# A change to a kernel

A Trainium2 kernel in raw Bass. Each change is traced through the code before it is run; then its result is given, and at the end why.

## The inputs

From the reference program:

~~~python
D_MODEL = 1024
BATCH = 1
SEQ = 256
DEPTH = 1
DEC_BATCH = 8
DEC_SEQ = 1
PAST_LEN = 2048
PAGE_SIZE = 128
D_CONV = D_MODEL
CONV_W = 3
D_SSM = D_MODEL
SSM_H = 16
SSM_GROUPS = D_SSM // SSM_H
STATE_N = 64
DT_MIN = 0.001
DT_MAX = 0.1
N_EXPERTS = 64
TOP_K = 8
N_ROUTE_GROUPS = 8
TOPK_GROUPS = 4
D_EXPERT = 256
D_SHARED = 256
ROUTED_SCALE = 2.5
LN_EPS = 1e-5
ALPHA = (2.0 * DEPTH) ** 0.25
BETA = (8.0 * DEPTH) ** -0.25
D_IN = 3 * D_CONV + D_SSM + 2 * D_MODEL
kernel_name = "hybrid_shortconv_s5_moe_decode_step"
F32 = jnp.float32
~~~

The reference program's inputs, by name, type and shape:

~~~text
x_prompt: float32 [1, 256, 1024]
x_sample: float32 [8, 1, 1024]
state_conv: float32 [1, 8, 2, 1024]
state_ssm_re: float32 [1, 8, 64, 64]
state_ssm_im: float32 [1, 8, 64, 64]
w_in: float32 [1, 1024, 6144]
b_in: float32 [1, 6144]
conv_w: float32 [1, 3, 1024]
w_conv_out: float32 [1, 1024, 1024]
a_re: float32 [1, 64, 64]
a_im: float32 [1, 64, 64]
log_dt: float32 [1, 64]
ssm_b_re: float32 [1, 64, 64, 16]
ssm_b_im: float32 [1, 64, 64, 16]
ssm_c_re: float32 [1, 64, 16, 64]
ssm_c_im: float32 [1, 64, 16, 64]
ssm_d: float32 [1, 1024]
w_glu: float32 [1, 1024, 1024]
b_glu: float32 [1, 1024]
w_ssm_out: float32 [1, 1024, 1024]
w_o: float32 [1, 1024, 1024]
ln1_g: float32 [1, 1024]
ln1_b: float32 [1, 1024]
w_router: float32 [1, 1024, 64]
router_bias: float32 [1, 64]
w_gate: float32 [1, 64, 1024, 256]
w_up: float32 [1, 64, 1024, 256]
w_down: float32 [1, 64, 256, 1024]
ws_gate: float32 [1, 1024, 256]
ws_up: float32 [1, 1024, 256]
ws_down: float32 [1, 256, 1024]
ln2_g: float32 [1, 1024]
ln2_b: float32 [1, 1024]
~~~

## The kernel

This version passes the check below. Parts that the changes do not touch are left out, as marked.

~~~python
from contextlib import ExitStack
import numpy as np
import concourse.bass as bass
from concourse import mybir
ALU = mybir.AluOpType
ACT = mybir.ActivationFunctionType
AX = mybir.AxisListType
F32 = mybir.dt.float32
I32 = mybir.dt.int32
BF16 = mybir.dt.bfloat16
F32R = mybir.dt.float32r
P = 128
D = 1024
KC = D // P
LP = 256
NS = 8
T = LP + NS
G, H, N = 64, 16, 64
NT = G * N // P
PB = P // 32
SEG = 64
NSEG = LP // SEG
SS = NS // NSEG
ROW = SEG + SS
HC = KC // 2
E = 64
F = 256
FC = F // P
TOPK, RG, TOPG = 8, 8, 4
EG = E // RG
ROUTED_SCALE = 2.5
EPS = 1e-5
ALPHA = 2.0 ** 0.25
TC = 3
US, CG, XC, BG, GA, GB, CONV, GLU, SSM, OUT = (i * KC for i in range(10))
STRIPS = 10 * KC
RING = 4
UNIT = 2
UNITS = NT // UNIT
TURN_AT = 6
X_FROM = CG + 4
Y_FIRST = 6
Y_AFTER = {51: (0, Y_FIRST), 55: (Y_FIRST, KC)}
GELU_AFTER = [52, 52, 53, 53, 54, 54, 55, 55]
X_PARTS = 4
V_BIN = 0
V_BGLU = V_BIN + 6 * KC
V_CW = V_BGLU + KC
V_D = V_CW + 3 * KC
V_LN = V_D + KC
V_ARE = V_LN + 4 * KC
V_AIM = V_ARE + NT
V_LDT = V_AIM + NT
V_RB = V_LDT + NT
NV = V_RB + E
EXP_C = [1.0 / 5040, 1.0 / 720, 1.0 / 120, 1.0 / 24, 1.0 / 6, 0.5, 1.0, 1.0]
LN2_HI, LN2_LO = 0.693359375, -2.12194440e-4
PI2_A, PI2_B, PI2_C = 6.28125, 1.9350051879882812e-03, 3.0199159819567e-07
MAGIC = 12582912.0
GONE = -1e30
class Steps:
    def __init__(self, eng, sem):
        self.eng, self.sem, self.n = eng, sem, 0
    def did(self, ins):
        ins.then_inc(self.sem, 1)
        self.n += 1
        return self.n
    def settle(self):
        self.eng.wait_ge(self.sem, self.n)
def build(nc, x_t, w_front, vecs, b_sm, c_sm, h0, conv_state, w_router, w_gu, w_dn,
          o_y, o_conv_p, o_conv_s, o_ssm_p, o_ssm_s):
    with ExitStack() as ctx:
        def sb(name, shape, dt=F32):
            return ctx.enter_context(nc.sbuf_tensor(name, shape, dt))
        def sem(name):
            return ctx.enter_context(nc.semaphore(name))
        def carve(flat, *shapes):
            at, out = 0, []
            for shape in shapes:
                n = int(np.prod(shape))
                names = "abcd"[:len(shape)]
                v = flat[:, at:at + n].rearrange(f"p ({' '.join(names)}) -> p {' '.join(names)}", **{m: k for m, k in zip(names, shape)})
                out.append(v)
                at += n
            assert at <= flat.shape[1], (at, flat.shape)
            return out
        SL = 64
        SLOTS = 4
        PAIRS = E // 2
        BIG = float(1 << 20)
        GU_BANK = 0
        CHUNK_BANKS = (1, 7, 2, 3, 4, 5, 1, 7)
        ADDED_FIRST = 3
        EARLY_HALVES = 4
        LAST_ROWS = 6
        BIAS_AFTER = 5
        MEAN_BANK, SQUARE_BANK = (4, 2), (5, 6)
        SHARED_BANKS = (7, 4, 5, 1)
        TOTAL_BANK = 3
        LAST_BANKS = (3, 6, 1, 7, 0, 5, 4, 3)
        vec = sb("vec", [P, NV])
# ... lines 102 to 109 left out
        rounds = sb("rounds", [P, 2], I32)
# ... lines 111 to 136 left out
        top8, cmp, before, scores_t = carve(x_rows, (TC, RG, 8), (TC, RG, RG), (RG, RG), (2 * P,))
# ... lines 138 to 141 left out
        SLOT_PAIRS = ((4, 5), (0, 1), (2, 3))
        DOWN_PAIRS = ((4, 5), (0, 1), (2, 3), (7, 5), (0, 1), (2, 3))
        gu = [gu_ring[:, i] for i in range(SLOTS)] + [gu_4, gu_5]
        dn = [dn_ring[:, i] for i in range(SLOTS)] + [dn_4, dn_5, dn_6, dn_7]
# ... lines 146 to 148 left out
        S, = carve(s_flat.bitcast(BF16), (2, TC, 2 * SL))
        pk, = carve(pk_flat.bitcast(BF16), (TC, E))
        wr_g = y_flat[:, D:D + KC * E].rearrange("p (k e) -> p k e", k=KC)
        HT = T - P
# ... lines 153 to 155 left out
        meta, dest, gain, row_sum, gain_sum, mean_gain, row_bias, dn_sums = carve(sml[:].rearrange("p a t -> p (a t)"), (2, 2), (2, 1), (2, 1), (2, 1), (1,), (1,), (1,), (FC, 2))
        r_, x1, sq = xcb[:], cgb[:], us[:]
        acc = x1
        POOL_SQUARES = 4
        strip_sums, weight_sum = (sml[:].rearrange("p a t -> p (a t)")[:, a:b] for a, b in ((0, KC * KC), (2 * NT, 2 * NT + KC)))
        tok = [P, P, NS]
        x_dram = nc.dram_tensor("x_rows_dram", [T, D], F32, kind="Internal").ap()
# ... lines 163 to 165 left out
        psum = ctx.enter_context(nc.psum_tensor("banks", [P, 8, 512], F32))
        X_BANKS = (psum[:, 0:2], psum[:, 2:4], psum[:, 4:6])
# ... lines 168 to 236 left out
        shared_silu = sem("shared_silu")
        shared_h = sem("shared_h")
        shared_dn = sem("shared_dn")
        shared_used = sem("shared_used")
        gu_in = [[sem(f"gu_slot{i}_half{h}_loaded") for h in range(2)] for i in range(6)]
        dn_in = [sem(f"dn_slot{i}_loaded") for i in range(8)]
        gu_last_rows = [sem(f"last_gu{j}_last_rows_loaded") for j in range(2)]
        dn_last_rows = [sem(f"last_dn{j}_last_rows_loaded") for j in range(2)]
        dve_idx = sem("dve_idx")
        shifted = sem("positions_shifted")
        select_ready = sem("select_ready")
        selected = sem("selected")
        idx_ready = sem("idx_ready")
# ... lines 250 to 253 left out
        gu_done = sem("gu_done")
        silu_done = sem("silu_done")
        hx_ready = sem("hx_ready")
        dn_done = sem("dn_done")
        gain_ready = sem("gain_ready")
        first_term = sem("first_term_ready")
        y_split = sem("y_split")
        last_dn = sem("last_dn_half_done")
        last_rows = sem("last_rows_ready")
        channels_summed = sem("channels_summed")
        rows_summed = sem("last_but_one_rows_summed")
        rows_read = sem("last_but_one_rows_read")
        sum_centered = sem("sum_centered")
        row_means = sem("last_row_means_ready")
        dn_summed = [sem(f"last_dn_row_sums{f}_ready") for f in range(FC)]
# ... lines 269 to 276 left out
        added = sem("added")
        y_ready = sem("y_ready")
        stored = sem("stored")
        def over_segments(table, k):
            return table[:, UNIT * k:UNIT * k + UNIT].rearrange("p (o t) s -> p o t s", o=1).broadcast_to([P, NSEG, UNIT, SEG])
        def by_segments(ap):
            return ap.rearrange("p t (g s) -> p g t s", s=SEG)
        def half_prod(k, i):
            return (prod, prod_odd)[k // 2 % 2][:, k % 2, i].rearrange("p (g t s) -> p g t s", t=UNIT, s=SEG)
        def sine_product(c, u, r):
            return prod[:, c % 2, 2 * u + r].rearrange("p (g t s) -> p g t s", t=UNIT, s=SEG)
        def prompt_part(r, k):
            return xt[:, r, :, UNIT * k:UNIT * k + UNIT, 0:SEG]
        def samples(ap):
            return ap.rearrange("p t (g i) -> p g t i", i=SS)
        def strip_count(n):
            return 16 * (n // RING + (0 if n % RING < 2 else 1))
        with nc.Block() as block:
            PER_TURN = 6
            TURNS = (PAIRS - 2) // PER_TURN
            MORE = (6, 5, 5, 6)
            MOST = TURNS + sum(MORE)
            assert 2 + PER_TURN * TURNS == PAIRS and len(MORE) == T // SL
            def n_turns(eng):
                eng.wait_ge(lists_ready, 1)
                return eng.value_load(rounds[0:1, 0:1], min_val=TURNS, max_val=MOST)
            QUARTERS = 4
            SHARED_AT = (None, (0, 1), (2,), (3,), (4,), (5,), (6, 7))
            @block.sync
            def _(sp):
# ... lines 307 to 320 left out
                def load_gu(s, w, halves=range(2)):
                    for h in halves:
                        sp.dma_start(gu[s][:, HC * h:HC * h + HC], w[:, HC * 2 * F * h:HC * 2 * F * (h + 1)]).then_inc(gu_in[s][h], 16)
                parts = [("gu", 2, 0), ("dn", 2, 0), ("gu", 3, 1), ("dn", 3, 1), ("gu", 0, 4), ("dn", 4, 2), ("gu", 4, 2), ("dn", 5, 3), ("gu", E, 3), ("dn", E, 6)]
                pieces = [(kind, e, s, h) for kind, e, s in parts for h in range(2 if kind == "gu" else 1)]
                for n in range(RING, STRIPS):
# ... lines 327 to 341 left out
                    if n > GLU + 2 and (len(pieces) > 1 or n == STRIPS - 1):
# ... lines 343 to 347 left out
                        else:
                            sp.dma_start(dn[s], w_dn[e]).then_inc(dn_in[s], 16)
                sp.wait_ge(strips_done, STRIPS)
                sp.wait_ge(weights_summed, KC)
                load_gu(5, w_gu[1])
                sp.dma_start(dn[4], w_dn[0]).then_inc(dn_in[4], 16)
                sp.wait_ge(stat_out, 2)
                sp.dma_start(dn[5], w_dn[1]).then_inc(dn_in[5], 16)
                sp.wait_ge(x1_scaled, KC)
                sp.dma_start(dn[7], w_dn[6]).then_inc(dn_in[7], 16)
                for c in range(TC):
                    sp.wait_ge(xrow_ready, c + 1)
# ... lines 360 to 362 left out
                load_gu(3, w_gu[5], [0])
                sp.wait_ge(shared_gu, 2 * FC)
                load_gu(3, w_gu[5], [1])
                def gu_rows(e, first, end):
                    return w_gu[bass.ds(e, 1), :, 2 * F * first:2 * F * end].rearrange("o p f -> (o p) f")
                def last_refill(it, slots, downs, experts):
                    for j, (s, e) in enumerate(zip(slots, experts)):
                        if j == 0:
                            sp.wait_ge(gu_mid, it + 1)
                        sp.dma_start(gu[s][:, 0:HC], gu_rows(e, 0, HC)).then_inc(gu_in[s][0], 16)
                    sp.wait_ge(gu_done, it + 1)
                    for s, e in zip(slots, experts):
                        sp.dma_start(gu[s][:, HC:LAST_ROWS], gu_rows(e, HC, LAST_ROWS)).then_inc(gu_in[s][1], 16)
                    for j, (s, e) in enumerate(zip(slots, experts)):
                        sp.dma_start(gu[s][:, LAST_ROWS:KC], gu_rows(e, LAST_ROWS, KC)).then_inc(gu_last_rows[j], 16)
                    sp.wait_ge(dn_done, it + 1)
                    for s, e in zip(downs, experts):
                        sp.dma_start(dn[s][:, 0], w_dn[bass.ds(e, 1), :, 0:D].rearrange("o p f -> (o p) f")).then_inc(dn_in[s], 16)
                    for j, (s, e) in enumerate(zip(downs, experts)):
                        sp.dma_start(dn[s][:, 1], w_dn[bass.ds(e, 1), :, D:2 * D].rearrange("o p f -> (o p) f")).then_inc(dn_last_rows[j], 16)
                def refill(it, slots, downs, experts, halves=False):
                    if halves:
                        for h, through in enumerate((gu_mid, gu_done)):
                            sp.wait_ge(through, it + 1)
                            for s, e in zip(slots, experts):
                                sp.dma_start(gu[s][:, HC * h:HC * h + HC], w_gu[bass.ds(e, 1), :, HC * 2 * F * h:HC * 2 * F * (h + 1)].rearrange("o p f -> (o p) f")).then_inc(gu_in[s][h], 16)
                    else:
                        sp.wait_ge(gu_done, it + 1)
                        for s, e in zip(slots, experts):
                            sp.dma_start(gu[s], w_gu[bass.ds(e, 1)].rearrange("o p f -> (o p) f")).then_inc(gu_in[s][1], 16)
                    sp.wait_ge(dn_done, it + 1)
                    for s, e in zip(downs, experts):
                        if s is not None:
                            sp.dma_start(dn[s], w_dn[bass.ds(e, 1)].rearrange("o p f -> (o p) f")).then_inc(dn_in[s], 16)
                sp.wait_ge(lists_ready, 1)
                refills = sp.value_load(rounds[0:1, 1:2], min_val=TURNS - 1, max_val=MOST - 1)
                for it in range(5):
                    refill(it, SLOT_PAIRS[it % 3], DOWN_PAIRS[(it + 3) % 6] if it else (None, 5), [2 * it + 6, 2 * it + 7], halves=it < EARLY_HALVES)
                def turn_of_refills(q, last):
                    for k in range(5, 5 + PER_TURN):
                        args = (q * PER_TURN + k, SLOT_PAIRS[k % 3], DOWN_PAIRS[(k + 3) % 6], [(q * (2 * PER_TURN) + (2 * k + 6 + j)) % E for j in range(2)])
                        if last and k == 4 + PER_TURN:
                            last_refill(*args)
                        else:
                            refill(*args, halves=last and k == 3 + PER_TURN)
                whole_turns = sp.snap(refills - 1)
                with sp.Fori(0, whole_turns) as q:
                    turn_of_refills(q, False)
                turn_of_refills(whole_turns, True)
                for h in range(KC // 2):
                    sp.wait_ge(y_ready, 2 * h + 2)
# ... lines 414 to 467 left out
                def gather(u):
                    pool.sem_inc(rows_moved, 1)
                    pool.indirect_dma_start(x_rows, None, x_dram, bass.IndirectOffsetOnAxis(ap=idx[:, u:u + 1], axis=0),
                                            bounds_check=last_x, oob_is_err=False).then_inc(gathered[u], 16)
# ... lines 472 to 477 left out
                def gather_next(it, u):
                    pool.wait_ge(idx_ready, it + 3)
                    pool.wait_ge(turned, it + 2)
                    gather(u)
# ... lines 482 to 499 left out
            def _(act):
# ... lines 501 to 505 left out
                def projected(n, out, func):
                    act.wait_ge(strips_done, n + 1)
                    act.activation(out[:, n % KC], psum[:, 6 + n % 2, 0:T], func,
                                   bias=vec[:, V_BIN + n:V_BIN + n + 1]).then_inc(bank_free[n % 2], 1)
# ... lines 510 to 527 left out
                def gelu(c):
                    act.wait_ge(y_used, c + 1)
                    act.activation(us[:, c], us[:, c], ACT.Gelu_apprx_tanh).then_inc(z_ready, 1)
# ... lines 531 to 541 left out
                def squares(nth, src):
                    if nth == 0:
                        act.activation(sml[0:1, 22, 0:1], ones[0:1, 0:1], ACT.Abs_reciprocal_sqrt)
                    for n in range(KC):
                        act.wait_ge(centered, nth * KC + n + 1)
                        act.activation(sq[:, n], src[:, n], ACT.Square).then_inc(squared, 1)
                    act.wait_ge(eps_ready, 1)
                    act.wait_ge(stat_out, 2 * nth + 2)
                    act.activation(mu[:, 1], psum[:, SQUARE_BANK[nth], 0:T], ACT.Abs_reciprocal_sqrt, bias=eps, scale=1.0 / D).then_inc(std_ready, 1)
# ... lines 551 to 561 left out
                for c in range(TC):
                    act.wait_ge(xrow_turned, c + 1)
                    act.activation(xrow[c][0:tok[c]], psum[0:tok[c], 2 * (c % 2):2 * (c % 2) + 2].rearrange("p b f -> p (b f)"), ACT.Copy).then_inc(xrow_ready, 1)
                act.wait_ge(picks_ready, 1)
                act.activation(x_rows.rearrange("p (k m) -> p k m", m=P), ones[:].rearrange("p (o m) -> p o m", o=1).broadcast_to([P, KC, P]),
                               ACT.Copy, scale=0.0).then_inc(gathers_cleared, 1)
                turns = n_turns(act)
                def rows_in(it):
                    act.wait_ge(turned, it)
                    act.activation(xg.rearrange("p (b k) s -> p b (k s)", b=2), psum[:, 2:4], ACT.Copy).then_inc(xg_ready, 1)
                rows_in(1)
                for f in range(FC):
                    act.wait_ge(shared_gu, f + 1)
                    act.activation(sil[:, f], psum[:, SHARED_BANKS[f], 0:T], ACT.Silu).then_inc(shared_silu, 1)
                act.wait_ge(shared_gu, 2 * FC)
                act.wait_ge(x1_ready, KC)
                for n in range(KC):
                    act.activation(acc[:, n], x1[:, n], ACT.Copy, scale=ALPHA).then_inc(acc_ready, 1)
                def visit(it, u, first=False, last=False):
                    if last:
                        for j in range(2):
                            act.wait_ge(dn_in[DOWN_PAIRS[1][j]], turns * 32 + 16)
                            act.activation(sq[:].rearrange("p k t -> p (k t)")[:, j * D:j * D + D], dn[DOWN_PAIRS[1][j]][:, 0], ACT.Copy, accum_out=dn_sums[:, 0, j:j + 1]).then_inc(dn_summed[0], 1)
                    act.wait_ge(gu_done, it + 1)
                    if first:
                        act.wait_ge(shared_h, FC)
                    else:
                        act.wait_ge(hx_ready, it)
                    act.activation(sil_sl, psum[:, GU_BANK, 0:F], ACT.Silu).then_inc(silu_done, 1)
                    act.wait_ge(h_turned, it + 1)
                    act.activation(hT_sl.rearrange("p f s -> p (f s)"), psum[:, GU_BANK, 0:FC * 2 * SL], ACT.Copy).then_inc(hT_ready, 1)
                    if not last:
                        rows_in(it + 2)
                    if last:
                        act.wait_ge(gain_ready, it + 1)
                        act.activation(sml[0:1, 22, 0:1], ones[0:1, 0:1], ACT.Abs_reciprocal_sqrt)
                        act.wait_ge(row_means, 1)
                        for q in range(QUARTERS):
                            act.wait_ge(last_dn, 1 + q // 2)
                            cols = slice(D // QUARTERS * q, D // QUARTERS * (q + 1))
                            act.activation(y_rest[:, cols], psum[:, 4 + q // 2, D // QUARTERS * (q % 2):D // QUARTERS * (q % 2 + 1)], ACT.Identity,
                                           bias=row_bias, scale=gain[:, u]).then_inc(last_rows, 1)
                        return
                    act.wait_ge(dn_done, it + 1)
                    act.wait_ge(gain_ready, it + 1)
                    act.activation(y_pair[:, 0], psum[:, 4:6].rearrange("p b f -> p (b f)"), ACT.Copy, scale=gain[:, u]).then_inc(first_term, 1)
                visit(0, 0, first=True)
                with act.Fori(0, turns) as q:
# ... lines 610 to 617 left out
            def _(dve):
                st = Steps(dve, dve_own)
                def do(ins):
                    st.did(ins)
                    st.settle()
                V = vec
                a_re, a_im, ldt = (V[:, c:c + NT] for c in (V_ARE, V_AIM, V_LDT))
                S_ = [sml[:, i] for i in range(24)]
                dt_, ard, aid, mag, lr, li, fr, fi = S_[0:8]
                sin_, cos_, t0, t1, t2, t3 = S_[8:14]
                def exp(out, x):
                    do(dve.tensor_scalar(t0, x, 1.4426950408889634, MAGIC, ALU.mult, ALU.add))
                    do(dve.tensor_scalar(t0, t0, -MAGIC, None, ALU.add))
                    do(dve.tensor_scalar(t0, t0, -126.0, 127.0, ALU.max, ALU.min))
                    do(dve.scalar_tensor_tensor(t1, t0, -LN2_HI, x, ALU.mult, ALU.add))
                    do(dve.scalar_tensor_tensor(t1, t0, -LN2_LO, t1, ALU.mult, ALU.add))
                    do(dve.tensor_scalar(t2, t1, EXP_C[0], None, ALU.mult))
                    for c in EXP_C[1:-1]:
                        do(dve.scalar_tensor_tensor(t2, t2, c, t1, ALU.add, ALU.mult))
                    do(dve.tensor_scalar(t3.bitcast(I32), t0, 127.0, 8388608.0, ALU.add, ALU.mult))
                    do(dve.scalar_tensor_tensor(out, t2, EXP_C[-1], t3, ALU.add, ALU.mult))
# ... lines 639 to 669 left out
                def wide(v, m):
                    return v.rearrange("p (t o) -> p t o", o=1).broadcast_to([P, NT, m])
# ... lines 672 to 765 left out
                def turned_forward(k):
                    ct, sn = over_segments(cosT, k), over_segments(sinT, k)
                    g_re, g_im = prompt_part(0, k), prompt_part(1, k)
                    c = UNIT * k // PB
                    u = k % (PB // UNIT)
                    st.did(dve.tensor_tensor(sine_product(c, u, 0), g_im, sn, ALU.mult))
                    do(dve.tensor_tensor(sine_product(c, u, 1), g_re, sn, ALU.mult))
                    st.did(dve.tensor_tensor(g_re, g_re, ct, ALU.mult))
                    do(dve.tensor_tensor(g_im, g_im, ct, ALU.mult))
                    dve.tensor_tensor(g_re, g_re, sine_product(c, u, 0), ALU.subtract)
                    dve.tensor_tensor(g_im, g_im, sine_product(c, u, 1), ALU.add).then_inc(rot_done, 1)
                def skip_added(c):
                    dve.wait_ge(y_ready_ssm, c + 1)
                    y = psum[:, c % Y_FIRST, 0:T].rearrange("p (g s) -> p g s", s=ROW)
                    u_p = us[:, c, 0:LP].rearrange("p (g s) -> p g s", s=SEG)
                    u_s = us[:, c, LP:T].rearrange("p (g i) -> p g i", i=SS)
                    skip = V[:, V_D + c:V_D + c + 1]
                    dve.scalar_tensor_tensor(u_p, u_p, skip, y[:, :, 0:SEG], ALU.mult, ALU.add)
                    dve.scalar_tensor_tensor(u_s, u_s, skip, y[:, :, SEG:ROW], ALU.mult, ALU.add).then_inc(y_used, 1)
# ... lines 785 to 790 left out
                    def cw(k, n):
                        return V[:, V_CW + k * KC + n:V_CW + k * KC + n + 1]
# ... lines 793 to 826 left out
                def sum_weights(n):
                    dve.wait_ge(slot_loaded[n % RING], strip_count(n))
                    dve.tensor_reduce(strip_sums.rearrange("p (n k) -> p n k", n=KC)[:, n - OUT], ring[:, n % RING], AX.X, ALU.add).then_inc(weights_summed, 1)
                def sum_inputs(first, end):
                    for k in range(first, end):
                        do(dve.scalar_tensor_tensor(mu[:, 2], bgb[:, k], weight_sum[:, k:k + 1], mu[:, 2], ALU.mult, ALU.add))
                def residual(n):
                    dve.wait_ge(strips_done, n + 1)
                    dve.scalar_tensor_tensor(xcb[:, n % KC], xT[:, n % KC], ALPHA, psum[:, 6 + n % 2, 0:T], ALU.mult, ALU.add).then_inc(bank_free[n % 2], 1)
# ... lines 836 to 859 left out
                def center(nth, src, n):
                    dve.wait_ge(stat_out, 2 * nth + 1)
                    dve.scalar_tensor_tensor(src[:, n], psum[:, MEAN_BANK[nth], 0:T], -1.0 / D, src[:, n], ALU.mult, ALU.add).then_inc(centered, 1)
                def deviation(nth):
                    dve.wait_ge(centered, KC * (nth + 1))
                    dve.wait_ge(std_ready, nth + 1)
                    do(dve.scalar_tensor_tensor(mu[:, 2], psum[:, SQUARE_BANK[nth], 0:T], D * EPS, mu[:, 1], ALU.add, ALU.mult))
                    do(dve.scalar_tensor_tensor(mu[:, 2], mu[:, 2], -0.5 / D, mu[:, 1], ALU.mult, ALU.mult))
                    do(dve.scalar_tensor_tensor(mu[:, 0], mu[:, 2], 1.5, mu[:, 1], ALU.add, ALU.mult))
# ... lines 869 to 924 left out
                def select(u, pair, nth):
                    p2 = pos[:, :, bass.ds(pair * 2, 2)]
                    dve.tensor_tensor(S[:, u].rearrange("p c (j s) -> p c j s", j=2),
                                      iota[:, u].rearrange("p (c j s) -> p c j s", c=1, j=1).broadcast_to([P, TC, 2, SL]),
                                      p2.rearrange("p c (j s) -> p c j s", s=1).broadcast_to([P, TC, 2, SL]), ALU.is_equal).then_inc(select_ready, 1)
                    dve.wait_ge(select_ready, nth)
                    dve.tensor_scalar(p2, p2, -float(SL), None, ALU.add).then_inc(shifted, 1)
                def number(u, base):
                    dve.wait_ge(dve_idx, base + 2)
                    dve.tensor_scalar(dest[:, u], meta[:, u, 1:2], 0.0, BIG, ALU.is_equal, ALU.mult).then_inc(dve_idx, 1)
                    dve.wait_ge(dve_idx, base + 3)
                    dve.scalar_tensor_tensor(idx[:, u:u + 1], meta[:, u, 1:2], -1.0, dest[:, u], ALU.add, ALU.add).then_inc(idx_ready, 1)
                def indices(u, base):
                    for j in range(2):
                        h = slice(SL * j, SL * j + SL)
                        dve.tensor_reduce(meta[h, u], psum[h, 6, 6 * j:6 * j + 6].rearrange("p (q v) -> p q v", q=2), AX.X, ALU.add).then_inc(dve_idx, 1)
                    number(u, base)
# ... lines 942 to 967 left out
                for u in range(2):
                    dve.wait_ge(weights_out, u + 1)
                    for j in range(2):
                        h = slice(SL * j, SL * j + SL)
                        dve.tensor_reduce(meta[h, u, 0:1], psum[h, 6, 3 * j:3 * j + 3], AX.X, ALU.add).then_inc(weights_read, 1)
                for f in range(FC):
                    dve.wait_ge(shared_silu, f + 1)
                    dve.wait_ge(shared_gu, FC + f + 1)
                    dve.tensor_tensor(hT[:, f], sil[:, f], psum[:, SHARED_BANKS[FC + f], 0:T], ALU.mult).then_inc(shared_h, 1)
                turns = n_turns(dve)
                dve.wait_ge(numbers_ready, 1)
                dve.wait_ge(rows_stored, 16 * TC)
                dve.wait_ge(weights_read, 4)
                def add(n, first, bank):
                    dve.wait_ge(combined, first + (n + 1))
                    dve.tensor_tensor(acc[:, n], acc[:, n], psum[:, bank, 0:T], ALU.add).then_inc(added, 1)
                def sum_last_rows(j):
                    dve.wait_ge(dn_last_rows[j], 16)
                    dve.tensor_reduce(dn_sums[:, 1, j:j + 1], dn[DOWN_PAIRS[1][j]][:, 1], AX.X, ALU.add).then_inc(dn_summed[1], 1)
                def visit(it, u, before=None, last=False):
                    if last:
                        dve.wait_ge(dn_done, it)
                        dve.tensor_reduce(row_sum[:, 0], psum[:, 4:6].rearrange("p b f -> p (b f)"), AX.X, ALU.add).then_inc(rows_read, 1)
                    dve.wait_ge(idx_ready, it + 1)
                    dve.tensor_scalar(sw_last if last else sw[:, u], token_no, meta[:, u, 1:2], None, ALU.is_equal).then_inc(sw_ready, 1)
                    dve.tensor_copy(gain[:, u], meta[:, u, 0:1]).then_inc(gain_ready, 1)
                    if not last:
                        dve.wait_ge(selected, it + 1)
                        dve.wait_ge(shifted, it + 2)
                        select(u, (it + 2) % PAIRS, it + 3)
                    if last:
                        dve.wait_ge(channels_summed, 3)
                        dve.wait_ge(rows_read, 1)
                        do(dve.tensor_tensor(gain_sum, row_sum[:, 0], gain[:, 1 - u], ALU.mult))
                        dve.scalar_tensor_tensor(both_sums, sw[:, 1 - u], gain_sum, channel_sum, ALU.mult, ALU.add).then_inc(rows_summed, 1)
                        dve.wait_ge(gain_ready, it + 1)
                        do(dve.tensor_scalar(mean_gain, gain[:, u], -1.0 / D, None, ALU.mult))
                    if before is not None:
                        dve.wait_ge(added, before + 1)
                        for n in range(KC if last else ADDED_FIRST):
                            add(n, before, CHUNK_BANKS[n])
                    if last:
                        sum_last_rows(0)
                    dve.wait_ge(silu_done, it + 1)
                    dve.tensor_tensor(h_sl, sil_sl, psum[:, GU_BANK, F:2 * F], ALU.mult).then_inc(hx_ready, 1)
                    if before is not None and not last:
                        for n in range(ADDED_FIRST, KC):
                            add(n, before, CHUNK_BANKS[n])
                    if not last:
                        dve.wait_ge(selected, it + 3)
                        dve.wait_ge(turned, it + 1)
                        dve.wait_ge(sw_ready, it + 1)
                        dve.wait_ge(gain_ready, it + 1)
                        indices(u, it * 3 + 6)
                    if last:
                        sum_last_rows(1)
                        return
                    dve.wait_ge(first_term, it + 1)
                    dve.scalar_tensor_tensor(y_pair[:, 1], psum[:, 4:6].rearrange("p b f -> p (b f)"), gain[:, u], y_pair[:, 0], ALU.mult, ALU.subtract).then_inc(y_split, 1)
                visit(0, 0)
                dve.wait_ge(acc_ready, KC)
                dve.sem_inc(added, 1)
                with dve.Fori(0, turns) as q:
                    for k in range(1, 1 + PER_TURN):
                        visit(q * PER_TURN + k, k % 2, before=q * (PER_TURN * KC) + KC * (k - 1))
                visit(turns * PER_TURN + 1, 1, before=turns * (PER_TURN * KC), last=True)
                last = dve.snap(turns * (PER_TURN * KC) + KC)
                dve.wait_ge(added, last + 1)
                dve.wait_ge(stat_out, 3)
                for n in range(KC):
                    dve.scalar_tensor_tensor(acc[:, n], psum[:, MEAN_BANK[1], 0:T], -1.0 / D, acc[:, n], ALU.mult, ALU.add).then_inc(sum_centered, 1)
# ... lines 1039 to 1049 left out
            def _(pe):
                def strip(n, rhs, rhs_ready=None, between=None):
# ... lines 1052 to 1054 left out
                    for k in range(KC):
# ... lines 1056 to 1059 left out
                        if n == 1 and k % HC == 0:
                            pe.wait_ge(second_strip[k // HC], 16)
                        ins = pe.matmul(psum[:, 6 + n % 2, 0:T], ring[:, n % RING, k], rhs[:, k], start=(k == 0), stop=(k == KC - 1))
                        if k == KC - 1:
# ... lines 1064 to 1066 left out
                def state_inputs(c, r):
                    nth = 4 * c + 2 * r
                    if r == 0:
                        pe.wait_ge(bank_free[c % 2], c // 2 + 1)
                    if nth > 1:
                        pe.wait_ge(bx_used, nth - 1)
                    for i in range(PB):
                        rows = slice(32 * i, 32 * i + 32)
                        ins = pe.matmul(X_BANKS[(nth + i // UNIT) % 3][:, i % UNIT, 0:T], bT[rows, r, c, :], us[rows, c, :], start=True, stop=True)
                        if i % UNIT == UNIT - 1:
                            ins.then_inc(bx_ready, 1)
                def outputs(c):
                    pe.wait_ge(rot_done, PB // UNIT * (c + 1))
                    if c >= Y_FIRST:
                        pe.wait_ge(y_used, c - Y_FIRST + 1)
                    y = psum[:, c % Y_FIRST, 0:T]
                    for r in range(2):
                        for i in range(PB):
                            ins = pe.matmul(y[32 * i:32 * i + 32], cS[:, r, PB * c + i], xt[:, r, :, PB * c + i], start=(r == 0), stop=(r == 1))
                    ins.then_inc(y_ready_ssm, 1)
                def keep_warm(n, bank):
                    for _ in range(n):
                        pe.matmul(psum[:, bank, 0:P], ident[:], ident[:], start=True, stop=True)
# ... lines 1090 to 1101 left out
                    def inputs_between(k, n=n):
                        if k % HC == HC - 1:
                            state_inputs(n - X_FROM, k // HC)
# ... lines 1105 to 1122 left out
                def logits(first, end):
                    for k in range(first, end):
                        pe.wait_ge(centered, k + 1)
                        for half, tokens in enumerate((slice(0, HT), slice(P, T))):
                            ins = pe.matmul(psum[E * half:E * half + E, 0, 0:HT], wr_g[:, k], r_[:, k, tokens], start=(k == 0), stop=(k == KC - 1))
                    return ins
# ... lines 1129 to 1140 left out
                def turn_scores():
                    pe.wait_ge(scores_ready, 1)
                    for c, (half, at) in enumerate(((0, 0), (1, 0), (1, P))):
                        rows = slice(E * half, E * half + E)
                        ins = pe.transpose(scores_in[:, c], scores_t[rows, at:at + P], ident[rows, rows])
                    ins.then_inc(scores_turned, 1)
                def shared_in(f, first, end):
                    for k in range(first, end):
                        ins = pe.matmul(psum[:, SHARED_BANKS[f], 0:T], gu[3][:, k, f * P:f * P + P], x1[:, k], start=(k == 0), stop=(k == KC - 1))
                    if end == KC:
                        ins.then_inc(shared_gu, 1)
                    return ins
                def turn_x1(c, k):
                    return pe.transpose(psum[0:tok[c], 2 * (c % 2) + k // 4, (k % 4) * P:(k % 4) * P + P], x1[:, k, c * P:c * P + tok[c]], ident[:])
# ... lines 1155 to 1177 left out
                def select_part(u, q, out):
                    for c in range(TC):
                        ins = pe.matmul(psum[:, 6, 0:6], S[:, u, c], val[:, c, u * 2:u * 2 + 2, q], start=(c == 0), stop=(c == TC - 1))
                    ins.then_inc(out, 1)
                def select(u, pair):
                    for c in range(TC):
                        ins = pe.matmul(psum[:, 6, 0:12], S[:, u, c], val[:, c, bass.ds(pair * 2, 2)].rearrange("p e q v -> p (e q v)"), start=(c == 0), stop=(c == TC - 1))
                    ins.then_inc(selected, 1)
                def turn():
                    for k in range(KC):
                        ins = pe.transpose(psum[:, 2 + k // 4, (k % 4) * P:(k % 4) * P + P], x_rows[:, k * P:k * P + P], ident[:])
                    ins.then_inc(turned, 1)
# ... lines 1190 to 1192 left out
                pe.wait_ge(xrow_ready, TC)
                shared_in(3, 0, HC).then_inc(shared_mid, 1)
                pe.wait_ge(select_ready, 2)
                pe.wait_ge(idx_ready, 1)
# ... lines 1197 to 1207 left out
                turns = n_turns(pe)
                def combine_chunk(n, u, bank, shared=False):
                    for term in range(2):
                        ins = pe.matmul(psum[:, bank, 0:T], y_pair[:, term, n * P:n * P + P], sw[:, u], start=(term == 0 and not shared), stop=(term == 1))
                    ins.then_inc(combined, 1)
                def shared_down(n, bank):
                    for f in range(FC):
                        ins = pe.matmul(psum[:, bank, 0:T], dn[6][:, f, n * P:n * P + P], hT[:, f], start=(f == 0), stop=False)
                    return ins
                def combine(u, first, shared):
                    for n in range(KC):
                        if CHUNK_BANKS[n] in CHUNK_BANKS[:n]:
                            pe.wait_ge(added, first + (CHUNK_BANKS.index(CHUNK_BANKS[n]) + 2))
                        if n in shared:
                            pe.wait_ge(dn_in[6], 16)
                            shared_down(n, CHUNK_BANKS[n])
                        combine_chunk(n, u, CHUNK_BANKS[n], shared=(n in shared))
                def banks_added(first, *banks):
                    last = max(n for n in range(KC) if CHUNK_BANKS[n] in banks)
                    pe.wait_ge(added, first + (last + 2))
                def visit(it, u, slots, downs, loaded, halves, first_down=None, before=None, gathers=None, shared=(), by_halves=True):
                    pe.wait_ge(xg_ready, it + 1)
                    for k in range(KC):
                        for j in range(2):
                            shared_first = 16 if slots[j] == 3 else 0
                            if k == 0:
                                pe.wait_ge(gu_in[slots[j]][0], 16 * halves + shared_first)
                            if k == (HC if by_halves else 0):
                                pe.wait_ge(gu_in[slots[j]][1], loaded + shared_first)
                            if k == LAST_ROWS and gathers is None:
                                pe.wait_ge(gu_last_rows[j], 16)
                            ins = pe.matmul(psum[SL * j:SL * j + SL, GU_BANK, :], xg[:, k, SL * j:SL * j + SL], gu[slots[j]][:, k],
                                            start=(k == 0), stop=(k == KC - 1))
                        if k == HC - 1:
                            ins.then_inc(gu_mid, 1)
                            if gathers is None:
                                pe.wait_ge(y_split, it)
                                pe.wait_ge(sw_ready, it)
                                pe.wait_ge(rows_read, 1)
                                combine(1 - u, before, shared)
                    ins.then_inc(gu_done, 1)
                    if gathers is None:
                        pe.wait_ge(rows_summed, 1)
                        banks_added(before, MEAN_BANK[1])
                        pe.matmul(psum[:, MEAN_BANK[1], 0:T], ones[:], both_sums, start=True, stop=True).then_inc(stat_out, 1)
                    elif before is not None:
                        pe.wait_ge(y_split, it)
# ... lines 1255 to 1260 left out
                    if gathers is not None:
                        pe.wait_ge(gathered[1 - u], gathers)
                        if before is not None:
                            banks_added(before, 2, 3)
# ... lines 1265 to 1269 left out
                    if before is None:
                        pe.wait_ge(shared_h, FC)
                    for j in range(2):
                        pe.wait_ge(dn_in[downs[j]], loaded if downs[j] != 4 and downs[j] != 7 else first_down)
                    pe.wait_ge(hT_ready, it + 1)
                    if before is not None:
                        banks_added(before, 4, 5)
                    def down(h, f):
                        for j in range(2):
                            ins = pe.matmul(psum[SL * j:SL * j + SL, 4 + h, :], hT_sl[:, f, SL * j:SL * j + SL],
                                            dn[downs[j]][:, f, h * 512:h * 512 + 512], start=(f == 0), stop=(f == FC - 1))
                        return ins
                    if gathers is not None:
                        for h in range(2):
                            for f in range(FC):
                                ins = down(h, f)
                        ins.then_inc(dn_done, 1)
                        return
                    for j in range(2):
                        pe.wait_ge(dn_last_rows[j], 16)
                    for f in range(FC):
                        ins = down(0, f)
                    ins.then_inc(last_dn, 1)
                    for f in range(FC):
                        pe.wait_ge(dn_summed[f], 2)
                    for j in range(2):
                        for f in range(FC):
                            ins = pe.matmul(psum[SL * j:SL * j + SL, GU_BANK, 0:1], hT_sl[:, f, SL * j:SL * j + SL], dn_sums[:, f, j:j + 1], start=(f == 0), stop=(f == FC - 1))
                    ins.then_inc(rows_summed_last, 1)
                    for f in range(FC):
                        ins = down(1, f)
                    ins.then_inc(last_dn, 1)
                def turn_of_pairs(q, shared=False, last=False):
                    for k in range(1, 1 + PER_TURN):
                        visit(q * PER_TURN + k, k % 2, SLOT_PAIRS[k % 3], DOWN_PAIRS[k % 6], q * 32 + (16 * (k // 3) + 16), 1 + k // 3 + (last and k == PER_TURN), q * 16 + (16 if k == 3 else 32),
                              before=q * (PER_TURN * KC) + KC * (k - 1), gathers=q * 48 + 16 * ((k + 1) // 2 + 1), shared=SHARED_AT[k] if shared else (), by_halves=last and k == PER_TURN)
                visit(0, 0, SLOT_PAIRS[0], DOWN_PAIRS[0], 16, 1, 16, gathers=16)
                turn_of_pairs(0)
                turn_of_pairs(1, shared=True)
                earlier = pe.value_load(rounds[0:1, 1:2], min_val=TURNS - 1, max_val=MOST - 1)
                with pe.Fori(2, earlier) as q:
                    turn_of_pairs(q)
                turn_of_pairs(earlier, last=True)
                visit(turns * PER_TURN + 1, 1, SLOT_PAIRS[1], DOWN_PAIRS[1], turns * 32 + 16, 3, before=turns * (PER_TURN * KC))
                pairs = pe.snap(turns * PER_TURN + 2)
                pe.wait_ge(sw_ready, pairs)
                all_added = pe.snap(turns * (PER_TURN * KC) + (KC + 1))
                pe.wait_ge(added, all_added)
                for n in range(KC):
                    pe.wait_ge(last_rows, QUARTERS if LAST_BANKS[n] in (4, 5) else 1 + n // 2)
                    if LAST_BANKS[n] in LAST_BANKS[:n]:
                        pe.wait_ge(centered, KC + LAST_BANKS.index(LAST_BANKS[n]) + 1)
                    pe.matmul(psum[:, LAST_BANKS[n], 0:T], y_rest[:, n * P:n * P + P], sw_last, start=True, stop=True).then_inc(combined, 1)
                for k in range(POOL_SQUARES, KC):
                    pe.wait_ge(squared, KC + k + 1)
                    pe.matmul(psum[:, SQUARE_BANK[1], 0:T], ones[:], sq[:, k], start=(k == POOL_SQUARES), stop=False)
                pe.wait_ge(last_squares_summed, POOL_SQUARES - 1)
                pe.matmul(psum[:, SQUARE_BANK[1], 0:T], ones[:], sq[:, 0], start=False, stop=True).then_inc(stat_out, 1)
def kernel(x_prompt, x_sample, state_conv, state_ssm_re, state_ssm_im,
           w_in, b_in, conv_w, w_conv_out, a_re, a_im, log_dt,
# ... lines 1330 to 1334 left out
    def a(x):
        return np.asarray(x)
    def chunks(v):
        return np.moveaxis(a(v).reshape(v.shape[:-1] + (KC, P)), -1, 0)
    def strips(w):
        return a(w).reshape(KC, P, -1, P).transpose(2, 1, 0, 3)
    def by_state(v):
        v = a(v).reshape(v.shape[:-2] + (NT, P))
        return np.moveaxis(v, -1, 0)
# ... lines 1344 to 1364 left out
    def experts_in(g, u, n):
        w = np.concatenate([a(g).reshape(n, KC, P, F), a(u).reshape(n, KC, P, F)], axis=3)
        return w.transpose(0, 2, 1, 3).reshape(n, P, KC * 2 * F)
    def experts_out(w, n):
        return a(w).reshape(n, FC, P, D).transpose(0, 2, 1, 3).reshape(n, P, FC * D)
# ... lines 1370 to 1383 left out
    args = {}
    for name in arrays:
        arrays[name] = np.ascontiguousarray(arrays[name])
        args[name] = nc.dram_tensor(name, arrays[name].shape, F32, kind="ExternalInput").ap()
    for name, shape in outs.items():
        args[name] = nc.dram_tensor(name, shape, F32, kind="ExternalOutput").ap()
# ... lines 1390 to 1400 left out
~~~

## The check

Each version is built for the chip and then run in the instruction-level simulator with its race detector on. The run must end, and the outputs must be finite and agree with the reference within bounds. A version can fail by a data race, a semaphore race, a deadlock, NaN or inf, wrong values, a read of memory that it has not written, or a refusal by the build. The simulator fills memory that was never written with NaN and refuses most reads of bytes that still belong to an earlier tile.

## Change 1, to the kernel above

~~~diff
--- before.py
+++ after.py
@@ -92,7 +92,8 @@
         CHUNK_BANKS = (1, 7, 2, 3, 4, 5, 1, 7)
         ADDED_FIRST = 3
         EARLY_HALVES = 4
-        LAST_ROWS = 6
+        LATE_HALVES = 3
+        LAST_PIECES = ((0, 2), (2, 4), (4, 6), (6, 8))
         BIAS_AFTER = 5
         MEAN_BANK, SQUARE_BANK = (4, 2), (5, 6)
         SHARED_BANKS = (7, 4, 5, 1)
@@ -240,6 +241,7 @@
         shared_used = sem("shared_used")
         gu_in = [[sem(f"gu_slot{i}_half{h}_loaded") for h in range(2)] for i in range(6)]
         dn_in = [sem(f"dn_slot{i}_loaded") for i in range(8)]
+        gu_second_rows = [sem(f"last_gu{j}_second_rows_loaded") for j in range(2)]
         gu_last_rows = [sem(f"last_gu{j}_last_rows_loaded") for j in range(2)]
         dn_last_rows = [sem(f"last_dn{j}_last_rows_loaded") for j in range(2)]
         dve_idx = sem("dve_idx")
@@ -366,15 +368,14 @@
                 def gu_rows(e, first, end):
                     return w_gu[bass.ds(e, 1), :, 2 * F * first:2 * F * end].rearrange("o p f -> (o p) f")
                 def last_refill(it, slots, downs, experts):
-                    for j, (s, e) in enumerate(zip(slots, experts)):
-                        if j == 0:
+                    for piece, (first, end) in enumerate(LAST_PIECES):
+                        if piece == 0:
                             sp.wait_ge(gu_mid, it + 1)
-                        sp.dma_start(gu[s][:, 0:HC], gu_rows(e, 0, HC)).then_inc(gu_in[s][0], 16)
-                    sp.wait_ge(gu_done, it + 1)
-                    for s, e in zip(slots, experts):
-                        sp.dma_start(gu[s][:, HC:LAST_ROWS], gu_rows(e, HC, LAST_ROWS)).then_inc(gu_in[s][1], 16)
-                    for j, (s, e) in enumerate(zip(slots, experts)):
-                        sp.dma_start(gu[s][:, LAST_ROWS:KC], gu_rows(e, LAST_ROWS, KC)).then_inc(gu_last_rows[j], 16)
+                        if piece == 2:
+                            sp.wait_ge(gu_done, it + 1)
+                        for j, (s, e) in enumerate(zip(slots, experts)):
+                            landed = (gu_in[s][0], gu_second_rows[j], gu_in[s][1], gu_last_rows[j])[piece]
+                            sp.dma_start(gu[s][:, first:end], gu_rows(e, first, end)).then_inc(landed, 16)
                     sp.wait_ge(dn_done, it + 1)
                     for s, e in zip(downs, experts):
                         sp.dma_start(dn[s][:, 0], w_dn[bass.ds(e, 1), :, 0:D].rearrange("o p f -> (o p) f")).then_inc(dn_in[s], 16)
@@ -404,7 +405,7 @@
                         if last and k == 4 + PER_TURN:
                             last_refill(*args)
                         else:
-                            refill(*args, halves=last and k == 3 + PER_TURN)
+                            refill(*args, halves=last and k > 3 + PER_TURN - LATE_HALVES)
                 whole_turns = sp.snap(refills - 1)
                 with sp.Fori(0, whole_turns) as q:
                     turn_of_refills(q, False)
@@ -592,6 +593,10 @@
                     act.activation(hT_sl.rearrange("p f s -> p (f s)"), psum[:, GU_BANK, 0:FC * 2 * SL], ACT.Copy).then_inc(hT_ready, 1)
                     if not last:
                         rows_in(it + 2)
+                    else:
+                        act.wait_ge(dn_last_rows[0], 16)
+                        act.wait_ge(dn_summed[0], 2)
+                        act.activation(sq[:].rearrange("p k t -> p (k t)")[:, 0:D], dn[DOWN_PAIRS[1][0]][:, 1], ACT.Copy, accum_out=dn_sums[:, 1, 0:1]).then_inc(dn_summed[1], 1)
                     if last:
                         act.wait_ge(gain_ready, it + 1)
                         act.activation(sml[0:1, 22, 0:1], ones[0:1, 0:1], ACT.Abs_reciprocal_sqrt)
@@ -984,10 +989,7 @@
                 def sum_last_rows(j):
                     dve.wait_ge(dn_last_rows[j], 16)
                     dve.tensor_reduce(dn_sums[:, 1, j:j + 1], dn[DOWN_PAIRS[1][j]][:, 1], AX.X, ALU.add).then_inc(dn_summed[1], 1)
-                def visit(it, u, before=None, last=False):
-                    if last:
-                        dve.wait_ge(dn_done, it)
-                        dve.tensor_reduce(row_sum[:, 0], psum[:, 4:6].rearrange("p b f -> p (b f)"), AX.X, ALU.add).then_inc(rows_read, 1)
+                def visit(it, u, before=None, last=False, sums_rows=False):
                     dve.wait_ge(idx_ready, it + 1)
                     dve.tensor_scalar(sw_last if last else sw[:, u], token_no, meta[:, u, 1:2], None, ALU.is_equal).then_inc(sw_ready, 1)
                     dve.tensor_copy(gain[:, u], meta[:, u, 0:1]).then_inc(gain_ready, 1)
@@ -995,6 +997,10 @@
                         dve.wait_ge(selected, it + 1)
                         dve.wait_ge(shifted, it + 2)
                         select(u, (it + 2) % PAIRS, it + 3)
+                    if before is not None:
+                        dve.wait_ge(added, before + 1)
+                        for n in range(KC if last else ADDED_FIRST):
+                            add(n, before, CHUNK_BANKS[n])
                     if last:
                         dve.wait_ge(channels_summed, 3)
                         dve.wait_ge(rows_read, 1)
@@ -1002,12 +1008,6 @@
                         dve.scalar_tensor_tensor(both_sums, sw[:, 1 - u], gain_sum, channel_sum, ALU.mult, ALU.add).then_inc(rows_summed, 1)
                         dve.wait_ge(gain_ready, it + 1)
                         do(dve.tensor_scalar(mean_gain, gain[:, u], -1.0 / D, None, ALU.mult))
-                    if before is not None:
-                        dve.wait_ge(added, before + 1)
-                        for n in range(KC if last else ADDED_FIRST):
-                            add(n, before, CHUNK_BANKS[n])
-                    if last:
-                        sum_last_rows(0)
                     dve.wait_ge(silu_done, it + 1)
                     dve.tensor_tensor(h_sl, sil_sl, psum[:, GU_BANK, F:2 * F], ALU.mult).then_inc(hx_ready, 1)
                     if before is not None and not last:
@@ -1022,14 +1022,21 @@
                     if last:
                         sum_last_rows(1)
                         return
+                    if sums_rows:
+                        dve.wait_ge(dn_done, it + 1)
+                        dve.tensor_reduce(row_sum[:, 0], psum[:, 4:6].rearrange("p b f -> p (b f)"), AX.X, ALU.add).then_inc(rows_read, 1)
                     dve.wait_ge(first_term, it + 1)
                     dve.scalar_tensor_tensor(y_pair[:, 1], psum[:, 4:6].rearrange("p b f -> p (b f)"), gain[:, u], y_pair[:, 0], ALU.mult, ALU.subtract).then_inc(y_split, 1)
                 visit(0, 0)
                 dve.wait_ge(acc_ready, KC)
                 dve.sem_inc(added, 1)
-                with dve.Fori(0, turns) as q:
+                earlier = dve.value_load(rounds[0:1, 1:2], min_val=TURNS - 1, max_val=MOST - 1)
+                def turn_of_pairs(q, last=False):
                     for k in range(1, 1 + PER_TURN):
-                        visit(q * PER_TURN + k, k % 2, before=q * (PER_TURN * KC) + KC * (k - 1))
+                        visit(q * PER_TURN + k, k % 2, before=q * (PER_TURN * KC) + KC * (k - 1), sums_rows=last and k == PER_TURN)
+                with dve.Fori(0, earlier) as q:
+                    turn_of_pairs(q)
+                turn_of_pairs(earlier, last=True)
                 visit(turns * PER_TURN + 1, 1, before=turns * (PER_TURN * KC), last=True)
                 last = dve.snap(turns * (PER_TURN * KC) + KC)
                 dve.wait_ge(added, last + 1)
@@ -1234,16 +1241,18 @@
                                 pe.wait_ge(gu_in[slots[j]][0], 16 * halves + shared_first)
                             if k == (HC if by_halves else 0):
                                 pe.wait_ge(gu_in[slots[j]][1], loaded + shared_first)
-                            if k == LAST_ROWS and gathers is None:
+                            if k == LAST_PIECES[1][0] and gathers is None:
+                                pe.wait_ge(gu_second_rows[j], 16)
+                            if k == LAST_PIECES[3][0] and gathers is None:
                                 pe.wait_ge(gu_last_rows[j], 16)
                             ins = pe.matmul(psum[SL * j:SL * j + SL, GU_BANK, :], xg[:, k, SL * j:SL * j + SL], gu[slots[j]][:, k],
                                             start=(k == 0), stop=(k == KC - 1))
                         if k == HC - 1:
                             ins.then_inc(gu_mid, 1)
                             if gathers is None:
+                                pe.wait_ge(rows_read, 1)
                                 pe.wait_ge(y_split, it)
                                 pe.wait_ge(sw_ready, it)
-                                pe.wait_ge(rows_read, 1)
                                 combine(1 - u, before, shared)
                     ins.then_inc(gu_done, 1)
                     if gathers is None:
@@ -1301,8 +1310,8 @@
                     ins.then_inc(last_dn, 1)
                 def turn_of_pairs(q, shared=False, last=False):
                     for k in range(1, 1 + PER_TURN):
-                        visit(q * PER_TURN + k, k % 2, SLOT_PAIRS[k % 3], DOWN_PAIRS[k % 6], q * 32 + (16 * (k // 3) + 16), 1 + k // 3 + (last and k == PER_TURN), q * 16 + (16 if k == 3 else 32),
-                              before=q * (PER_TURN * KC) + KC * (k - 1), gathers=q * 48 + 16 * ((k + 1) // 2 + 1), shared=SHARED_AT[k] if shared else (), by_halves=last and k == PER_TURN)
+                        visit(q * PER_TURN + k, k % 2, SLOT_PAIRS[k % 3], DOWN_PAIRS[k % 6], q * 32 + (16 * (k // 3) + 16), 1 + k // 3 + (last and k > PER_TURN - LATE_HALVES), q * 16 + (16 if k == 3 else 32),
+                              before=q * (PER_TURN * KC) + KC * (k - 1), gathers=q * 48 + 16 * ((k + 1) // 2 + 1), shared=SHARED_AT[k] if shared else (), by_halves=last and k > PER_TURN - LATE_HALVES)
                 visit(0, 0, SLOT_PAIRS[0], DOWN_PAIRS[0], 16, 1, 16, gathers=16)
                 turn_of_pairs(0)
                 turn_of_pairs(1, shared=True)
@@ -1310,7 +1319,7 @@
                 with pe.Fori(2, earlier) as q:
                     turn_of_pairs(q)
                 turn_of_pairs(earlier, last=True)
-                visit(turns * PER_TURN + 1, 1, SLOT_PAIRS[1], DOWN_PAIRS[1], turns * 32 + 16, 3, before=turns * (PER_TURN * KC))
+                visit(turns * PER_TURN + 1, 1, SLOT_PAIRS[1], DOWN_PAIRS[1], turns * 32 + 16, 4, before=turns * (PER_TURN * KC))
                 pairs = pe.snap(turns * PER_TURN + 2)
                 pe.wait_ge(sw_ready, pairs)
                 all_added = pe.snap(turns * (PER_TURN * KC) + (KC + 1))
~~~

### Trace

1. Hunks in order.
   - Constants: `LAST_ROWS` goes; `LATE_HALVES = 3` and `LAST_PIECES` arrive.
   - Two semaphores, `gu_second_rows[0..1]`, are added.
   - SP `last_refill`: four pieces of rows (0,2), (2,4), (4,6), (6,8) per slot, with semaphores `gu_in[s][0]`, `gu_second_rows[j]`, `gu_in[s][1]`, `gu_last_rows[j]`.
   - SP `turn_of_refills`: `halves` for k = 7, 8, 9 of the last turn instead of k = 9.
   - ACT last visit: a Copy over `dn[0][:, 1]` into `sq`, accumulating into `dn_sums[:, 1, 0:1]`, incrementing `dn_summed[1]`.
   - DVE `visit`: the `row_sum` reduce of banks 4 and 5 moves into the visit before the last one; the last adds move above the `channels_summed` block; `sum_last_rows(0)` goes.
   - DVE loop: split into `Fori(0, earlier)` plus a final turn.
   - PE: waits for the new pieces, `rows_read` tested earlier, `halves` and `by_halves` for k = 4..6, and 4 in place of 3 for the last visit.

2. Do the late halves match? SP's last turn has q = `refills - 1`. PE treats the same `rounds` word as its last turn index, so it is turns−1 and q = turns−2. Refills k = 7, 8, 9 are it = 6·turns−5, −4, −3, and they feed the visits three later: 6·turns−2, −1, 0. These are PE's k = 4, 5, 6, where `k > PER_TURN - LATE_HALVES` holds. The two sides agree.

3. Half-0 counts. Pair 1 (slots 0, 1) gets the initial load, visit 4 (early refill it = 1), the late k = 4 visit and the last visit: 16, 32, 48, 64. PE asks 1+1+1 = 3 at k = 4 and 4 at the end. Pair 2 gets initial, visit 5 and late k = 5: it asks 3, with 16 more for slot 3's shared load. Pair 0 gets initial, visits 3 and 6, then the late one: 4 asked. Half 1 rises on every refill, so `loaded` still fits.

4. Last pieces. `last_refill` has k = 10, it = 6·turns−2, slots (0,1). Pieces 0 and 1 overwrite rows 0..3 after `gu_mid` ≥ it+1; pieces 2 and 3 overwrite rows 4..7 after `gu_done` ≥ it+1. PE waits at k = 0, 2, 4, 6 before the matching rows, each at a full 16 on its own count. Every read is covered by its piece's own semaphore.

5. ACT's new sum. `dn_last_rows[0]` ≥ 16 covers the bytes read. The scratch `sq[0:D]` was written by ACT's first sum; `wait_ge(dn_summed[0], 2)` settles that. `dn_summed[1]` gets one increment from ACT and one from DVE's `sum_last_rows(1)`, and PE waits for 2, the total. PE's final combines follow that wait, so the squares that reuse `sq` follow the scratch write as far as the printed lines show. No cycle: the DMA depends only on `dn_done` of visit 6·turns−2.

6. DVE loop. `earlier` = turns−1 whole turns, then `turn_of_pairs(earlier, last=True)`, then visit 6·turns+1. That gives the same visits as before. `n_turns` already waited for `lists_ready`, so `rounds` is written.

7. Does the moved `row_sum` reduce collide? In visit it = 6·turns, DVE now does `wait_ge(dn_done, it + 1)` and reads `psum[:, 4:6]` on all partitions. ACT in the same visit does `wait_ge(dn_done, it + 1)`, `wait_ge(gain_ready, it + 1)` and reads `psum[:, 4:6]` into `y_pair[:, 0]`. `gain_ready` was raised near the start of DVE's visit, so it does not order the two. DVE's `wait_ge(first_term, it + 1)` stands after the reduce. Both engines are released by the same `dn_done`.

8. Formerly the reduce sat in the last visit, after the previous visit's `first_term` wait, so ACT's read was over. The Trainium skill's PSUM page says that any two engines accessing one bank and quadrant at once raise `PSUM_COLLISION`, ScalarE read with VectorE read included. Here banks 4 and 5 in all four quadrants are read by both with no order. Whether the simulator's detector counts read against read is not decided by the printed lines.

9. What went with the reordered adds? The old last visit had `wait_ge(channels_summed, 3)` before any `add`. Now the eight `add` calls, which write `acc[:, n]`, stand above it. `both_sums` is `sw * gain_sum + channel_sum`, where `gain_sum` carries the last-but-one pair's contribution. So `channel_sum` must be the total of `acc` without that contribution, which is exactly what these adds put in.

10. Is there another order between the summing of `acc` and the adds? The adds wait `combined`; PE's last combine waits `rows_read`, `y_split`, `sw_ready`. DVE raises all three, and none tells that the channel summer has finished. The code that raises `channels_summed` is left out, as are parts of PE's visit. If it reads `acc` directly, three steps long, the only printed wait that kept DVE off `acc` until it ended is now too late. The late wait still protects the read of `channel_sum` itself.

11. Deadlock? The last visit's adds need PE's combine, which needs `rows_read`, raised in the previous visit. PE's `rows_summed` wait comes after its `gu_done` increment and combine. In visit 6·turns DVE waits `dn_done` after its adds and indices, which PE's `banks_added(before, 4, 5)` needs. No cycle appears.

12. Forecast. Counts, slots and the loop split are consistent. Two orders were lost: ACT against DVE on banks 4 and 5 in visit 6·turns, certain to be unordered and met first, and the adds against the summing of `acc` in the last visit, likely. Both are races, so the likeliest result is an unordered access reported by the detector. A pass would need read-read bank sharing to be tolerated and an unseen wait to cover `acc`.

Verdict before the run: it fails with a data race (chance of passing: 27 in 100).

### Result

The version failed with a data race.

~~~text
PsumBankConflict: PSUM bank conflict (core 0): Activation READ(banks) and the earlier DVE READ(banks) both use PSUM bank 4, partitions 0-31, and nothing orders them: the earlier instruction is DVE instruction #1131 and engine Activation is only synchronized with DVE instructions through #1124.
Prior Instruction I-3254 : DVE TensorReduce wait:S[dn_done]>=R[DVE_tmp_3052] out=[dt.float32@sml_set+8:[[768, 128], [1, 1]]] in=[dt.float32@banks_set+2048:[[4096, 128], [1, 1024]]] op=AluOpType.add axis=AxisListType.X  update:S[last_but_one_rows_read]++1
Current Instruction I-1322 : ACT Activation wait:S[gain_ready]>=R[Activation_tmp_1304] out=[dt.float32r@y_pair_49_set:[[2048, 128], [1, 1024]]] in=[dt.float32@banks_set+2048:[[4096, 128], [1, 1024]], 0, dt.float32@sml_set+6:[[768, 128], [1, 1]], 0] func=ActivationFunctionType.Copy  update:S[first_term_ready]++1
~~~

## Trying a fix

Step 7 found this: DVE's `row_sum` reduce (I-3254) and ACT's Copy (I-1322) both read bank 4 after `dn_done`. The reduce must wait for `first_term`. Step 10's lost order likely remains too, so `channels_summed` moves above the last adds.

~~~diff
--- before.py
+++ after.py
@@ -998,4 +998,6 @@
                         dve.wait_ge(shifted, it + 2)
                         select(u, (it + 2) % PAIRS, it + 3)
+                    if last:
+                        dve.wait_ge(channels_summed, 3)
                     if before is not None:
                         dve.wait_ge(added, before + 1)
@@ -1003,5 +1005,4 @@
                             add(n, before, CHUNK_BANKS[n])
                     if last:
-                        dve.wait_ge(channels_summed, 3)
                         dve.wait_ge(rows_read, 1)
                         do(dve.tensor_tensor(gain_sum, row_sum[:, 0], gain[:, 1 - u], ALU.mult))
@@ -1024,5 +1025,5 @@
                         return
                     if sums_rows:
-                        dve.wait_ge(dn_done, it + 1)
+                        dve.wait_ge(first_term, it + 1)
                         dve.tensor_reduce(row_sum[:, 0], psum[:, 4:6].rearrange("p b f -> p (b f)"), AX.X, ALU.add).then_inc(rows_read, 1)
                     dve.wait_ge(first_term, it + 1)
~~~

`first_term` is raised when ACT's read completes, and that read itself waited for `dn_done`, so the reduce follows both. PE still waits for `rows_read` before it reuses the banks. The `channels_summed` wait again precedes the adds, as in the passing kernel, so no new cycle is expected. What remains is a fault in left-out lines, perhaps over ACT's scratch in `sq`; a pass is likely. Chance of passing: 83 in 100.

The patched version passed the check.

The run confirms that waiting for `first_term` cures the reported pair; nothing was run on a chip. It gives up DVE's reduce running beside ACT's copy, but keeps the reduce in the earlier visit. Moving `channels_summed` guesses at left-out lines and was not tested alone, so that hunk is not proven. It keeps the last adds behind the whole channel sum, as before the change, which may be more order than needed.

## Why change 1 failed

The rule comes from the message and the Trainium skill's PSUM page: two engines on one bank and quadrant must be ordered, reads against reads included.

In the passing kernel the reduce opened the last visit. The previous visit's `dve.wait_ge(first_term, it + 1)` stood before it, so ACT's copy had completed.

A chip would be harmed when the two reads overlap, and one `dn_done` helps release both: that page measured `PSUM_COLLISION`, with mostly wrong data for colliding readers. Not run on a chip here.

The trace in hindsight. Steps 7 and 8 decided it. The result settles step 8's open doubt: the checker does count read against read.

The counts recomputed agree: refills 6·turns−5 to 6·turns−3 feed visits 6·turns−2 to 6·turns, and half-0 asks are 3, 3, 4 and 4, the last being the last visit's.

Steps 9 and 10 rested on left-out lines that raise `channels_summed`. That second fault is possible but was never shown by a run: the patched version guards against it with the full count of 3 before the last adds. Whether a smaller count would do is not decided by the printed lines.

To carry over. When a PSUM access moves to an earlier place on its engine, check whether another engine's access to the same bank and quadrant was ordered only by a wait that now comes after it; a shared producer semaphore orders neither reader against the other, and two engines' reads of one bank and quadrant conflict when nothing orders them.
